# A change to a kernel

A Trainium2 kernel in Tile. Each change is traced through the code before it is run; then its result is given, and at the end why.

## The inputs

From the reference program:

~~~python
D_MODEL = 1024
BATCH = 1
SEQ = 512
DEPTH = 1
HEAD_DIM = 64
MIX_WIDTH = D_MODEL
N_HEADS_A = (MIX_WIDTH // 2) // HEAD_DIM
N_HEADS_B = (MIX_WIDTH // 2) // HEAD_DIM
D_NOPE = HEAD_DIM
D_ROPE = HEAD_DIM // 2
KV_RANK = 2 * HEAD_DIM
V_DIM = HEAD_DIM
IDX_HEADS = 8
IDX_DIM = HEAD_DIM
TOPK_MAX = 256
Q_BLOCK = 128
DILATED_PATTERNS = ((128, 1), (512, 4), (2048, 16))
CROSS_HEADS = 4
CROSS_HEAD_DIM = D_MODEL // CROSS_HEADS
MEM_TOKENS = 256
D_FF = 4 * D_MODEL
ROPE_THETA = 10000.0
NORM_EPS = 1e-6
IN_SIZES = (N_HEADS_A * D_NOPE,
            N_HEADS_A * D_ROPE,
            KV_RANK,
            D_ROPE,
            IDX_HEADS * IDX_DIM,
            IDX_DIM,
            IDX_HEADS,
            3 * N_HEADS_B * HEAD_DIM)
IN_COLS = 512 + 256 + 128 + 32 + 512 + 64 + 8 + 1536 if D_MODEL == 1024 else int(np.sum(IN_SIZES))
DEPTH_2 = 2
GRID_W = 64
CTX_LEN = 256
MIX_WIDTH_2 = D_MODEL
S5_WIDTH = (3 * MIX_WIDTH_2) // 4
S5_H = 16
S5_P = 64
CONV_K = 3
def setup_inputs(seed=0):
    out = dict(first_inputs(seed))
    for name, value in second_inputs(seed + 1).items():
        if name != "x":
            out[name + "_2"] = value
    return out
def setup_inputs(seed=0):
    import zlib
    import numpy as np
    out = dict(_drawn_inputs(seed))
    spreads = {}
    factors = {'norm_mix_g': 3.369,
     'kv_norm_g': 8.0,
     'norm_cross_g': 8.0,
     'norm_mem_g': 8.0,
     'norm_mlp_g': 3.66,
     'norm_final_g': 3.396,
     'ctx_2': 64.0,
     'c_ctx_2': 64.0,
     'norm_g_2': 8.0,
     'ada_b_2': 3.788,
     's5_lam_re_2': 64.0,
     's5_lam_im_2': 38.976,
     's5_log_step_2': 55.712,
     's5_b_re_2': 48.64,
     's5_b_im_2': 45.264,
     's5_c_re_2': 51.76,
     's5_c_im_2': 54.728,
     's5_d_2': 7.582,
     's5_glu_w_2': 2.945,
     's5_glu_b_2': 42.579,
     'pool_scale_2': 40.98,
     'final_g_2': 7.983}
    for name, (base, spread) in spreads.items():
        noise = np.random.default_rng([zlib.crc32(name.encode()), seed]).standard_normal(out[name].shape)
        drawn = base * np.exp(spread * noise) if base else spread * noise
        out[name] = __import__('jax').numpy.asarray(drawn.astype(out[name].dtype))
    for name, factor in factors.items():
        out[name] = (out[name] * factor).astype(out[name].dtype)
    return out
~~~

## The kernel

This version passes the check below. Parts that the changes do not touch are left out, as marked.

~~~python
import math
from itertools import chain
import numpy as np
import concourse.bass as bass
import concourse.tile as tile
from concourse import bacc, mybir
from concourse._compat import with_exitstack
from concourse.bass_utils import run_bass_kernel_spmd
from concourse.masks import make_identity
F32 = mybir.dt.float32
F32R = mybir.dt.float32r
AF = mybir.ActivationFunctionType
OP = mybir.AluOpType
AX = mybir.AxisListType
PSUM = bass.MemoryType.PSUM
S = 512
# ... lines 17 to 20 left out
def shape_constants():
# ... lines 22 to 56 left out
    for g, win in enumerate((2, 4, 8, 16)):
        m = np.zeros((S, S))
        for q in range(S):
            lo, hi = max(q - win // 2, 0), min(q + win // 2, S)
# ... lines 61 to 68 left out
class Net:
# ... lines 70 to 75 left out
    def setup(self):
# ... lines 77 to 83 left out
        self.ps = P("ps", 1, space=PSUM)
# ... lines 85 to 93 left out
    def b8(self, name, shape, dtype=F32, pool=None):
        return (pool or self.big).tile(list(shape), dtype, tag="b8", name=self.nm(name))
    def wload(self, src, nk, cols, tile=None, parts=1):
# ... lines 97 to 104 left out
        for j in range(parts):
            u = slice(j * nk // parts, (j + 1) * nk // parts)
# ... lines 107 to 112 left out
            for k in range(u.start, u.stop, m):
                k = slice(k, min(k + m, u.stop))
# ... lines 115 to 117 left out
    def bank(self, tag, bufs):
        return self.ps.tile([128, 512], F32, tag=tag, bufs=bufs, name=self.nm(tag))
    def mm(self):
        return self.bank("mm", 3)
    def trp(self):
        return self.bank("tr", 2)
# ... lines 124 to 137 left out
    def mm3(self, out, ks, first=True, final=True):
        nc = self.nc
        n = len(ks)
        for i, ((lh, ll), (rh, rl)) in enumerate(ks):
# ... lines 142 to 159 left out
    def tok(self, hT, w, i, c, evac):
        wh, wl = w
        n = wh.shape[2]
        p = self.mm()[:, :n]
        t = slice(i * 128, i * 128 + 128)
        self.mm3(p, [((h[:, t], l[:, t]), (wh[:, k], wl[:, k])) for k, (h, l) in enumerate(hT)])
        self.flush()
        evac(i, c, n, p)
    def gemm_ch(self, hT, W, cols, evac, first=0, ready=()):
# ... lines 169 to 172 left out
        for g, parts in groups:
            ws = [ready[n] if n < len(ready) else self.wload(W, nk, cols[n]) for n in g]
            self.step()
            for q in range(parts):
                t = slice(q * nt // parts, (q + 1) * nt // parts)
                for n, (wh, wl) in zip(g, ws):
                    for m in range(wh.shape[2] // 128):
                        p = self.mm()[:, :nt // parts]
                        u = slice(m * 128, m * 128 + 128)
                        self.mm3(p, [((wh[:, k, u], wl[:, k, u]), (h[:, t], l[:, t])) for k, (h, l) in enumerate(hT)])
                        self.flush()
                        evac(cols[n][0] + m * 128, t, p)
    def gemm_wide(self, hT, W, cols, evac, blocks=range(NB), then=None, ready=(), hold=False):
# ... lines 186 to 190 left out
        def part(p, i, q, w):
            t = slice(i * 128, i * 128 + 128)
# ... lines 193 to 195 left out
        for c in cols:
            n = c[1] - c[0]
            if then and c is cols[-1]:
                ws = [load(c, q) for q in range(2)]
                self.step()
                for i in blocks:
                    p = self.mm()[:, :n]
# ... lines 203 to 207 left out
            ps = {}
            for q in range(2):
                w = load(c, q)
                self.step()
                for i in blocks:
                    if q == 0:
                        ps[i] = (self.bank("pv", 1) if i == 3 else self.mm())[:, :n]
                    part(ps[i], i, q, w)
                    if q == 1:
                        evac(i, c[0], n, ps[i])
        if then and not hold:
            self.flush(True)
    def row(self, ap, dst, queue=None):
        (queue or self.nc.gpsimd).dma_start(dst, bass.AP(tensor=ap.tensor, offset=ap.offset, ap=[[0, 128], [1, dst.shape[1]]]))
        return dst
# ... lines 223 to 230 left out
    def new_T(self, what, nk=8, nt=S, pool=None):
        per = 2048 // nt
        g = [(self.b8(what + "h", (128, per, nt), F32R, pool), self.b8(what + "l", (128, per, nt), F32R, pool))
             for _ in range(nk // per)]
        return g, [(h[:, k], l[:, k]) for h, l in g for k in range(per)]
    def to_T(self, h, parts, i, perm=False):
        nc = self.nc
        t = slice(i * 128, i * 128 + 128)
        per = parts[0][0].shape[1]
        nk = per * len(parts)
        for k0 in range(0, nk, 4):
            p = self.trp().rearrange("p (k t) -> p k t", t=128)
            for k in range(4):
                nc.tensor.transpose(p[:, k], h[:, (k0 + k) * 128:(k0 + k + 1) * 128], self.ident)
            hi, lo = parts[k0 // per]
            k = k0 % per
# ... lines 247 to 266 left out
    def rope(self, src, dst, cos, sin, nh, d):
# ... lines 268 to 276 left out
        nc.vector.tensor_add(dst, a, b)
# ... lines 278 to 281 left out
    def tr(self, srcs, dst, vec=False):
# ... lines 283 to 285 left out
        for k, s in enumerate(srcs):
            nc.tensor.transpose(p[:m, k], s, self.ident)
        if vec:
            nc.vector.tensor_copy(dst, p[:m])
        else:
            nc.scalar.activation(dst, p[:m], AF.Copy)
    def proj(self):
# ... lines 293 to 295 left out
        ts = [slice(i * 128, i * 128 + 128) for i in range(NB)]
# ... lines 297 to 314 left out
        self.kaT = [self.b8("kaT", (128, 4, 512)) for _ in range(2)]
        self.qaT = [self.b8("qaT", (128, 4, 512)) for _ in range(2)]
        self.kbT = self.b8("kbT", (128, 4, 512), pool=self.big2)
        self.qbT = self.b8("qbT", (128, 4, 512), pool=self.big2)
        self.va = self.b8("va", (128, NB, 512), pool=self.big2)
        self.vb = self.b8("vb", (128, NB, 512), pool=self.big2)
        qk = [self.b8("qk", (128, 16, 128), F32R) for _ in range(2)]
# ... lines 322 to 352 left out
        def e_idx(i, c, n, p):
# ... lines 354 to 359 left out
            def late():
# ... lines 361 to 363 left out
                for b in range(2):
                    u, v = slice(64 * b, 64 * b + 64), slice(64 - 64 * b, 128 - 64 * b)
# ... lines 366 to 381 left out
        def e_b(dst, base):
            def f(i, c, n, p):
# ... lines 384 to 387 left out
                self.after(1, lambda: self.tr([t[:, :128], t[:, 128:]], dst[:, h0 // 2:h0 // 2 + 2, ts[i]], vec=bool(i % 2)))
# ... lines 389 to 402 left out
        for a in range(4):
            p = self.mm()
# ... lines 405 to 408 left out
        for i in range(NB):
            p = self.mm()
            nc.tensor.matmul(p, ckvT[:, ts[i]], wuv.rearrange("p h v -> p (h v)"), start=True, stop=True)
            nc.scalar.activation(self.va[:, i], p, AF.Copy)
        def e_qr(i, c, n, p):
            t = self.t4k("qr")[:, :256]
            self.rope(R3(sbuf(p, n), 32), R3(t, 32), c32[i], s32[i], 8, 32)
            def late():
# ... lines 417 to 419 left out
                for k in range(2):
                    for q in range(4):
                        dst, src = self.qaT[k][64:96, q, ts[i]], pp[q * 32:q * 32 + 32, k]
                        if q % 2:
                            nc.vector.tensor_copy(dst, src)
                        else:
                            nc.scalar.activation(dst, src, AF.Copy)
# ... lines 427 to 436 left out
    def index(self, i, qi, acc):
# ... lines 438 to 440 left out
        for h in range(8):
            p = self.bank("sc", 2)[:, :w]
# ... lines 443 to 469 left out
    def attend(self, i, kind):
        nc = self.nc
        w = (i + 1) * 128
        ts = slice(i * 128, i * 128 + 128)
        o = []
        def weights(hp):
            es = []
            for b in range(2):
                h = 2 * hp + b
                p = self.bank("sc", 2)[:, :w]
                u = slice(64 * b, 64 * b + 64)
# ... lines 481 to 488 left out
        def turn(es):
            pt = self.t4k("pt")
            for b, e in enumerate(es):
# ... lines 492 to 494 left out
                dst = pt[:, b * 512:b * 512 + w]
                if b:
                    nc.vector.tensor_copy(dst, pp[:, :w])
                else:
                    nc.scalar.activation(dst, pp[:, :w], AF.Copy)
            return pt
        def values(hp, pt):
            if hp == 0:
                o.append(self.bank("pv", 1).rearrange("p (h t) -> p h t", t=128))
# ... lines 504 to 530 left out
    def mem_path(self):
        nc, A = self.nc, self.A
        self.kcT = [self.b8("kcT", (128, 8, 256), F32R, self.big2) for _ in range(2)]
        self.vc = self.b8("vc", (128, 2, 1024), pool=self.big2)
# ... lines 535 to 539 left out
    def cross(self):
# ... lines 541 to 552 left out
        op.append((self.b8("och", (128, 4, 512), F32R, self.big2), self.b8("ocl", (128, 4, 512), F32R)))
# ... lines 554 to 557 left out
        def weights(i, h):
            ts = slice(i * 128, i * 128 + 128)
            p = self.bank("sc", 2)[:, :256]
# ... lines 561 to 569 left out
        def values(i, h, pt):
            ts = slice(i * 128, i * 128 + 128)
            if h % 2 == 0:
                o[0] = self.bank("pv", 1).rearrange("p (k t) -> p k t", t=128)
# ... lines 574 to 594 left out
        self.up0 = self.wload(A["w_up"][0], 8, (0, 256), tile=self.b8)
# ... lines 596 to 635 left out
    def ada(self):
# ... lines 637 to 647 left out
        for g in range(6):
# ... lines 649 to 671 left out
            def late(g=g, part=part, vs=vs, acc=acc, bt=bt, gt=gt):
                n = 64 * len(vs)
                p = self.bank("sc", 2)
                for v in vs:
                    for q in range(2):
                        u = slice(64 * v + 32 * q, 64 * v + 32 * q + 32)
                        nc.tensor.matmul(p[u], ones, acc[v][:, q * 512:q * 512 + 512], start=True, stop=True,
                                         tile_position=(0, u.start))
# ... lines 680 to 688 left out
    def chunk_major(self, p, UC, m0, n):
        nc = self.nc
        for m in range(128 // n):
            dst = UC[:n, :, m0 + m]
            src = p[m * n:(m + 1) * n].rearrange("p (g h) -> p g h", h=16)
            if m % 2:
                nc.vector.tensor_copy(dst, src)
            else:
                nc.scalar.activation(dst, src, AF.Copy)
# ... lines 698 to 705 left out
    def s5_inputs(self, hT, w, u, ctx):
        nc = self.nc
        n, nb = (32, 2) if ctx else (64, NB)
        UC = self.b8("UC", (128, 16, 8, 16))
# ... lines 710 to 725 left out
        V = nc.vector
# ... lines 727 to 736 left out
        V.tensor_scalar(n, n, 127.0, 8388608.0, op0=OP.add, op1=OP.mult)
        i = r.bitcast(mybir.dt.int32)
        V.tensor_copy(i, n)
        two = i.bitcast(F32)
# ... lines 741 to 743 left out
    def s5_load(self):
# ... lines 745 to 748 left out
        for r, ap in enumerate((A["s5_b_re_2"], A["s5_b_im_2"])):
# ... lines 750 to 755 left out
        for r, ap in enumerate((A["s5_c_re_2"], A["s5_c_im_2"])):
            yield
            for q0 in (0, 3):
                t = self.ptile("c")
# ... lines 760 to 765 left out
                    nc.tensor.transpose(p[:, q * 128:(q + 1) * 128], t[:, q * 128:(q + 1) * 128], self.ident)
                nc.scalar.activation(cp[:, r, q0 * 128:q0 * 128 + 384], p, AF.Copy, scale=(-1.0 if r else 1.0))
        self.ds = ds = self.pp.tile([128, 12], F32, tag="ds", bufs=1, name="ds")
        nc.vector.memset(ds, 0.0)
        dap = A["s5_d_2"]
        for q in range(4):
            for o in range(3):
                nc.sync.dma_start(ds[32 * q:32 * q + 16, o * 4:(o + 1) * 4],
                                  bass.AP(tensor=dap.tensor, offset=dap.offset + o * 256 + (q % 2) * 128 + (q // 2) * 16,
                                          ap=[[1, 16], [32, 4]]))
    def s5_tables(self):
        nc, A = self.nc, self.A
        V = nc.vector
        N = 48
        lre, lim, st, x1, x2, x3, x4, nr, ni, sn, s2, e1, kr, ki, den, dr = [
            t[:N, k * 128:(k + 1) * 128] for t in [self.ptile("tab") for _ in range(4)] for k in range(4)]
        for ap, dst in ((A["s5_lam_re_2"], lre), (A["s5_lam_im_2"], lim)):
            for q in range(6):
                nc.sync.dma_start(dst[q * 8:(q + 1) * 8].rearrange("l (g p) -> l g p", g=2),
                                    bass.AP(tensor=ap.tensor, offset=ap.offset + 1024 * q, ap=[[64, 8], [512, 2], [1, 64]]))
        ap = A["s5_log_step_2"]
        for q in range(6):
            nc.sync.dma_start(st[q * 8:(q + 1) * 8, 0:2],
                                bass.AP(tensor=ap.tensor, offset=ap.offset + 16 * q, ap=[[1, 8], [8, 2]]))
        V.tensor_copy(st[:, 2:4], self.exp(st[:, 0:2], [t[:, 0:2] for t in (x1, x2, x3, x4)], False))
        sb = st[:, 2:4][:, :, None].to_broadcast([N, 2, 64])
        R = lambda t: t.rearrange("p (g q) -> p g q", g=2)
        th = s2
        V.tensor_mul(R(th), R(lim), sb)
        V.tensor_mul(R(kr), R(lre), sb)
        yield
        V.tensor_copy(e1, self.exp(kr, (x1, x2, x3, x4), True))
        V.tensor_scalar(x1, th, 1.0 / (2 * math.pi), 12582912.0, op0=OP.mult, op1=OP.add)
        V.tensor_scalar(x1, x1, -12582912.0, None, op0=OP.add)
        c1, c2 = 6.28125, 0.0019340515136718750
        c3 = 2 * math.pi - c1 - c2
        for c in (c1, c2, c3):
            V.scalar_tensor_tensor(th, x1, -c, th, op0=OP.mult, op1=OP.add)
        V.tensor_scalar(th, th, -3.1415925, 3.1415925, op0=OP.max, op1=OP.min)
        nc.scalar.activation(sn, th, AF.Sin)
        nc.scalar.activation(x2, th, AF.Sin, scale=0.5)
        V.tensor_mul(x2, x2, x2)
        V.tensor_scalar(x2, x2, -2.0, None, op0=OP.mult)
        yield
        V.scalar_tensor_tensor(x3, x2, 1.0, e1, op0=OP.add, op1=OP.mult)
        V.tensor_add(nr, x3, x2)
        V.scalar_tensor_tensor(ni, e1, 1.0, sn, op0=OP.add, op1=OP.mult)
        V.tensor_mul(den, lre, lre)
        V.tensor_mul(dr, lim, lim)
        V.tensor_add(den, den, dr)
        V.reciprocal(dr, den)
        V.tensor_mul(kr, nr, lre)
        V.tensor_mul(x3, ni, lim)
        V.tensor_add(kr, kr, x3)
        V.tensor_mul(kr, kr, dr)
        V.tensor_mul(ki, ni, lre)
        V.tensor_mul(x3, nr, lim)
        V.tensor_sub(ki, ki, x3)
        V.tensor_mul(ki, ki, dr)
        V.tensor_scalar(nr, nr, 1.0, None, op0=OP.add)
        p = self.trp()
        for k, t in enumerate((nr, ni, kr, ki)):
            nc.tensor.transpose(p[:, k * 48:(k + 1) * 48], t, self.ident[:N, :N])
        yield
        pw = self.pp.tile([128, 864], F32, tag="pw", bufs=1, name="pw")[:, :864].rearrange("p (r e n) -> p r e n", r=2, e=9)
        kap = self.pp.tile([128, 2, 48], F32, tag="kap", bufs=1, name="kap")
        V.memset(pw[:, 0, 0], 1.0)
        V.memset(pw[:, 1, 0], 0.0)
        V.tensor_copy(pw[:, :, 1], p[:, :96].rearrange("p (r n) -> p r n", r=2))
        V.tensor_copy(kap, p[:, 96:192].rearrange("p (r n) -> p r n", r=2))
        t = self.ptile("pow")
        for n, e in ((1, 1), (2, 2), (4, 4)):
            src, by = pw[:, :, 1:1 + n], pw[:, :, e:e + 1].to_broadcast([128, 2, n, 48])
            w = n * 48
            u, v = [t[:, q * 192:q * 192 + w].rearrange("p (n g) -> p n g", n=n) for q in range(2)]
            V.tensor_mul(u, src[:, 0], by[:, 0])
            V.tensor_mul(v, src[:, 1], by[:, 1])
            V.tensor_sub(pw[:, 0, e + 1:e + 1 + n], u, v)
            V.tensor_mul(u, src[:, 0], by[:, 1])
            V.tensor_mul(v, src[:, 1], by[:, 0])
# ... lines 846 to 858 stand in the diff
            V.tensor_mul(a, re, re)
            V.tensor_mul(x, im, im)
            V.tensor_sub(a, a, x)
            V.scalar_tensor_tensor(c, re, 2.0, im, op0=OP.mult, op1=OP.mult)
            V.tensor_scalar(b, c, -1.0, None, op0=OP.mult)
            re, im = a, c
        return pw, kap
    def s5_matrices(self, pw, kap):
        nc, A = self.nc, self.A
        V = nc.vector
        self.WinD = self.dram.tile([128, 24, 2, 2, 128], F32, name="WinD")
        self.ED = self.dram.tile([128, 24, 2, 2, 128], F32, name="ED")
        self.WD = self.dram.tile([48, 16, 240], F32, name="WD")
        pp = self.ptile
        bb, cp = self.bb, self.cp
        v3 = lambda t: t[:, :384].rearrange("p (n h) -> p n h", h=16)
        for q0 in (0, 3):
            b0, b1 = [v3(bb[:, r, q0 * 128:]) for r in range(2)]
            t0, t1 = v3(pp("tmp")), v3(pp("tmp"))
            kb = [kap[:, r, q0 * 8:q0 * 8 + 24, None].to_broadcast([128, 24, 16]) for r in range(2)]
            V.tensor_mul(t0, b1, kb[1])
            V.tensor_mul(t1, b0, kb[1])
            V.tensor_mul(b0, b0, kb[0])
            V.tensor_mul(b1, b1, kb[0])
            V.tensor_sub(b0, b0, t0)
            V.tensor_add(b1, b1, t1)
        yield
        z0 = self.pp.tile([128, 12, 16], F32, tag="z0", bufs=1, name="z0")
        ds = self.ds
        for q in range(4):
            u = slice(32 * q, 32 * q + 32)
            V.tensor_mul(z0[u], self.ident[u, None, 32 * q:32 * q + 16].to_broadcast([32, 12, 16]),
                         ds[u, :, None].to_broadcast([32, 12, 16]))
        def cmul(e0, step, b, q, l0, n, minus):
            add, sub = (V.tensor_sub, V.tensor_add) if minus else (V.tensor_add, V.tensor_sub)
            lam, B, dst = [], [], []
            c0 = q * 8 + l0
            for r in range(2):
                a = pw[:, r, :, c0:c0 + 4].rearrange("p e l -> p l e")
                a = a[:, :, e0:e0 + n] if step > 0 else a[:, :, e0 - n + 1:e0 + 1][:, :, ::-1]
                lam.append(a[:, :, :, None].to_broadcast([128, 4, n, 16]))
                a = b[:, r, c0 * 16:c0 * 16 + 64].rearrange("p (l h) -> p l h", h=16)
                B.append(a[:, :, None, :].to_broadcast([128, 4, n, 16]))
            for im in range(2):
                o, t = [pp("cm")[:, :4 * n * 16].rearrange("p (l k h) -> p l k h", k=n, h=16) for _ in range(2)]
                V.tensor_mul(o, lam[0], B[im])
                V.tensor_mul(t, lam[1], B[1 - im])
                (sub if im else add)(o, o, t)
                dst.append(o)
            return dst
        for d in (1, 0):
            for o in range(3):
                q = 3 * d + o
                for l0 in (0, 4):
                    gl = slice(o * 8 + l0, o * 8 + l0 + 4)
                    w4 = cmul(0 if d else 7, 1 if d else -1, bb, q, l0, 8, True)
                    e4 = cmul(8 if d else 0, -1 if d else 1, cp, q, l0, 9, False)
                    yield
                    for r, w in enumerate(w4):
                        st = pp("wst")[:, :512]
                        p = self.trp()
                        for l in range(4):
                            nc.tensor.transpose(p[:, l * 128:(l + 1) * 128], w[:, l].rearrange("p k h -> p (k h)"), self.ident)
                        nc.scalar.activation(st, p, AF.Copy)
# ... lines 923 to 929 stand in the diff
                            for s in range(4):
                                g = s % 2
                                l = 2 * m + s // 2
                                u = slice(64 * g, 64 * g + 64)
                                n0 = (q * 8 + l0 + l) * 16
                                nc.tensor.matmul(p[32 * s:32 * s + 32, m], bb[u, r, n0:n0 + 32],
                                                 e4[r][u, l, 1 - k0:9 - k0].rearrange("p k h -> p (k h)"),
                                                 start=(r == 0), stop=(r == 1), tile_position=(64 * g, 32 * s))
                    st = pp("lag")[:, :256].rearrange("p (l n) -> p l n", l=2)
                    nc.scalar.activation(st, p, AF.Copy)
                    zl = slice(o * 4 + l0 // 2, o * 4 + l0 // 2 + 2)
                    if d:
                        V.tensor_add(z0[:, zl], p[:, :, 112:], z0[:, zl])
                    else:
                        V.tensor_add(st[:, :, 0:16], p[:, :, 0:16], z0[:, zl])
                    n0, n1 = (0, 112) if d else (112, 240)
                    for s in range(4):
                        g0 = o * 16 + (s % 2) * 8 + l0 + s // 2
                        nc.sync.dma_start(self.WD[g0:g0 + 3:2, :, n0:n1].rearrange("l h n -> h l n"),
                                          st[32 * s:32 * s + 16, :, :n1 - n0])
    def vectors(self):
        nc, A = self.nc, self.A
        t = self.t4k("vecs")[:32, :128]
        nc.gpsimd.dma_start(t[0:12], A["conv_w_2"][0].rearrange("k (a p) -> (k a) p", p=128))
        nc.gpsimd.dma_start(t[12:16], A["pool_scale_2"].rearrange("o (a p) -> (o a) p", p=128))
        nc.gpsimd.dma_start(t[16:22], A["s5_glu_b_2"].rearrange("o (a p) -> (o a) p", p=128))
        p = self.trp()
        nc.tensor.transpose(p[:, :22], t[:22], self.ident[:22, :22])
        v = self.const.tile([128, 22], F32, name="vecs")
        nc.vector.tensor_copy(v, p[:, :22])
        self.conv_w, self.pool_s, self.glu_b = v[:, 0:12], v[:, 12:16], v[:, 16:22]
    def prep(self):
        with self.tc.tile_pool(name="pp", bufs=7) as self.pp:
            yield from self.s5_load()
            tables = yield from self.s5_tables()
            yield
            yield
            yield from self.s5_matrices(*tables)
    def ptile(self, name):
        return self.pp.tile([128, 576], F32, tag="pp", name=self.nm(name))
    def nat(self, src, hi, lo):
        f = lambda a: a.rearrange("p (c k) -> p k c", k=8)
        return src.rearrange("p (k c) -> p k c", k=8), f(hi), f(lo)
    def gated(self, gate):
        nc = self.nc
        def f(i, c, n, p):
            t = self.t4k("gt")[:, :n]
            nc.vector.tensor_mul(t, p, gate[:, c:c + n])
            nc.vector.tensor_add(self.x[i][:, c:c + n], t, self.x[i][:, c:c + n])
        return f
    def even_in(self, aT, ws):
        nc, A = self.nc, self.A
        V = nc.vector
        W = A["even_w_in_2"][0]
        gf, G, shift = self.rows
        hp, hT = self.new_T("hl")
        def latent(i):
            x = self.x[i]
            r = self.rms(x, D, self.t4k("junk"))
            pos = self.t4k("pos")
            nc.sync.dma_start(pos, A["k_pos"][i * 128:(i + 1) * 128])
            V.scalar_tensor_tensor(x, x, r, gf, op0=OP.mult, op1=OP.mult)
            V.tensor_add(x, x, pos)
            self.norm_T(x, G, hp, i, shift, perm=True, wait=5)
        self.gemm_tok(aT, A["w_down"][0][7 * 512:], cols(0, D, 512), self.add_to_x, last=2, then=latent, hold=True)
        U = [self.b8("U", (128, 16, 128)) for _ in range(3)]
        ws = ws + [self.wload(W, 8, (512, 768))]
        for ctx, h in ((True, self.cT), (False, hT)):
            for w, u in zip(ws, U):
                self.s5_inputs(h, w, u, ctx)
            self.flush(True)
        return hT, U
    def even(self, hT, U, vpool):
        nc, A = self.nc, self.A
        V = nc.vector
        W = A["even_w_in_2"][0]
        St = vpool.tile([128, 96, 2, 2, 24], F32, name="St")
        fl = St.rearrange("p s d r g -> p (s d r g)")
        def steps(d, j0, dj, n, g0, gn, swap):
            a = ((95 - j0) * 96 + 48 if d else j0 * 96) + g0
            ap = [list(fl.ap[0]), [-96 * dj if d else 96 * dj, n], [-24 if swap else 24, 2], [1, gn]]
            return bass.AP(tensor=fl.tensor, offset=fl.offset + a + (24 if swap else 0), ap=ap)
        def tree(g0, gn):
            mt = [self.t4k("tree"), self.t4k("tree")]
            for lev in range(5):
                h = 1 << lev
                n = 16 // h
                for d in range(2):
                    m1, m2 = mt[d][:, :4 * n * gn].rearrange("p (k m r g) -> k p m r g", k=2, m=n, r=2)
                    to = lambda t: t.to_broadcast([128, n, 2, gn])
                    if lev:
                        P3 = self.s5P[:, lev - 1, :, d * 24 + g0:d * 24 + g0 + gn]
                        a, b = to(P3[:, None, 0:1]), to(P3[:, None, 1:3])
                    else:
                        a, b = [to(t[:, None, d, :, g0:g0 + gn]) for t in (self.s5A, self.s5B)]
                    dst = steps(d, 2 * h - 1, 2 * h, n, g0, gn, False)
                    V.tensor_mul(m1, a, steps(d, h - 1, 2 * h, n, g0, gn, False))
                    V.tensor_mul(m2, b, steps(d, h - 1, 2 * h, n, g0, gn, True))
                    V.tensor_add(m1, m1, dst)
                    V.tensor_add(dst, m1, m2)
        for gp in range(24):
            o, l = divmod(gp, 8)
            if gp % 2 == 0:
                win = self.t4k("win").rearrange("p (j d r n) -> p j d r n", j=2, d=2, r=2)
                nc.sync.dma_start(win, self.WinD[:, gp:gp + 2])
            p = self.bank("sc", 2)[:, :384].rearrange("p (r n) -> p r n", r=4)
# ... lines 1036 to 1042 stand in the diff
                V.tensor_copy(dst, p)
            else:
                nc.scalar.activation(dst, p, AF.Copy)
        tree(0, 16)
        tree(16, 8)
        def at(d, j, swap=False):
            a = (95 - j) * 96 + 48 if d else j * 96
            ap = [list(fl.ap[0]), [-24, 2] if swap else [24, 2], [1, 24]]
            return bass.AP(tensor=fl.tensor, offset=fl.offset + a + (24 if swap else 0), ap=ap)
        mt = self.const.tile([128, 192], F32, name="scan").rearrange("p (d m r g) -> d m p r g", d=2, m=2, r=2)
        with self.behind(3000):
            for j in range(32, 96):
                for d in range(2):
                    V.tensor_mul(mt[d][0], self.s5A[:, d], at(d, j - 1))
                for d in range(2):
                    V.tensor_mul(mt[d][1], self.s5B[:, d], at(d, j - 1, swap=True))
                for d in range(2):
                    V.tensor_add(mt[d][0], mt[d][0], at(d, j))
                for d in range(2):
                    V.tensor_add(at(d, j), mt[d][0], mt[d][1])
        sz = [self.b8("sz", (128, 4, 512)) for _ in range(2)]
        def e_z(c, ts, p):
            k = (c - D) // 128
            nc.scalar.activation(sz[k // 4][:, k % 4], p, AF.Silu)
        ub = [self.t4.tile([128, NB, 256], F32R, tag="t4", name=self.nm("ub")) for _ in range(2)]
        def e_ub(i, c, n, p):
            t = self.t4k("ubf")[:, :n]
            nc.scalar.activation(t, p, AF.Copy)
            self.split(t, ub[0][:, i], ub[1][:, i])
        self.gemm_tok(hT, W, [(768, 1024)], e_ub)
        zc = cols(D, 2 * D, 256)
        self.gemm_ch(hT, W, zc[3:] + zc[:3], e_z)
        Ts = []
        for o in range(3):
            T = self.b8("T", (128, 16, 128))
            for k in range(8):
                src = bass.AP(tensor=self.WD.tensor, offset=self.WD.offset + o * 16 * 3840 + (7 - k) * 16,
                              ap=[[240, 16], [3840, 16], [1, 128]])
                nc.sync.dma_start(T[k * 16:(k + 1) * 16], src)
            Ts.append(T)
        yf = [self.t4.tile([128, 2, 512], F32R, tag="t4", name=self.nm("yf")) for _ in range(2)]
        fw = self.t4k("fw")
        fb, cc = fw[:, 0:256].rearrange("p (m n) -> p m n", m=2), fw[:, 256:512]
        nc.gpsimd.memset(fb, 0.0)
        nc.gpsimd.dma_start(cc, A["k_chan"])
        for g in range(4):
            q = slice(64 * (g % 2), 64 * (g % 2) + 64)
            nc.gpsimd.dma_start(fb[q, g // 2, q], A["fnet_w_2"][0, g])
        p = self.trp()
        for tr in range(2):
            for m in range(2):
                k = 2 * tr + m
                nc.tensor.matmul(p[:, k * 128:(k + 1) * 128], cc[:, tr * 128:(tr + 1) * 128], fb[:, m], start=True, stop=True)
        w12 = fw[:, 512:1024]
        nc.scalar.activation(w12, p, AF.Copy)
        minus = fw[:, 256:512]
        nc.scalar.activation(minus, p[:, 256:], AF.Copy, scale=-1.0)
        pq = []
        for a, b in ((0, 258), (258, 514)):
            wh, wl = self.wload(A["k_dft"], 4, (a, b))
            t = self.t4k("pq")[:, :2 * (b - a)].rearrange("p (m n) -> p m n", m=2)
            for m in range(2):
                p = self.mm()[:, :b - a]
                u = slice(m * 128, m * 128 + 128)
                self.mm3(p, [((ub[0][:, i, u], ub[1][:, i, u]), (wh[:, i], wl[:, i])) for i in range(NB)])
                nc.scalar.activation(t[:, m], p, AF.Copy)
            pq.append(t)
        for m in range(2):
            u = slice(m * 128, m * 128 + 128)
            t = self.t4k("fy")[:, :512]
            tk = t.rearrange("p (k c) -> p k c", k=8)
            cp = lambda dst, src: nc.scalar.activation(dst, src, AF.Copy)
            p = self.mm()[:, :258]
            nc.tensor.matmul(p, w12[:, u], pq[0][:, m], start=True, stop=False)
            nc.tensor.matmul(p[:, :256], w12[:, 256:][:, u], pq[1][:, m], start=False, stop=True)
            cp(tk[:, :, 0:32], p[:, :256].rearrange("p (k c) -> p k c", k=8))
            cp(t[:, 32:33], p[:, 256:257])
            p = self.mm()[:, :256]
            nc.tensor.matmul(p, w12[:, u], pq[0][:, m, :256], start=True, stop=False)
            nc.tensor.matmul(p, minus[:, u], pq[1][:, m], start=False, stop=True)
            cp(tk[:, 1:, 32:][:, ::-1, ::-1], p[:, 32:].rearrange("p (k c) -> p k c", k=7))
            cp(t[:, 33:64][:, ::-1], p[:, 1:32])
            V.tensor_mul(t, t, sz[1][:, 2 + m])
            self.split(*self.nat(t, yf[0][:, m], yf[1][:, m]))
        YCs = []
        for o, T in enumerate(Ts):
            YCs.append(self.t4k("YC").rearrange("p (k l h) -> p k l h", k=8, h=16))
            for l0 in (0, 4):
                p = self.bank("sc", 2).rearrange("p (l n) -> p l n", l=4)
                for l in range(4):
                    for g in range(2):
                        k = 8 * g + l0 + l
                        nc.tensor.matmul(p[64 * g:64 * g + 64, l], U[o][:, k, 32:96], T[:, k], start=True, stop=True)
                nc.scalar.activation(YCs[o][:, :, l0:l0 + 4].rearrange("p k l h -> p l k h"),
                                     p.rearrange("p l (k h) -> p l k h", h=16), AF.Copy)
        gate = self.row(self.adaD[0, 2 * D:3 * D], self.t4k("gate"))
        self.gemm_tok([(yf[0][:, m], yf[1][:, m]) for m in range(2)], A["even_w_out_2"][0][768:], cols(0, D, 512), self.gated(gate))
        ga = []
# ... lines 1141 to 1162 stand in the diff
                for k0 in (0, 4):
                    p = self.trp()
                    for k in range(4):
                        nc.tensor.transpose(p[:, k * 128:(k + 1) * 128], YC[:, k0 + k].rearrange("p l h -> p (l h)"), self.ident)
                    nc.scalar.activation(g_o.rearrange("p (g k c) -> p k g c", g=2, k=8)[:, k0:k0 + 4],
                                         p.rearrange("p (k g c) -> p k g c", k=4, g=2), AF.Gelu_apprx_tanh)
            self.after(1, late)
        self.flush()
        gT = []
        (gh, gl), = self.new_T("ga", nk=4)[0]
        gh2, gl2 = [self.t4.tile([128, 2, 512], F32R, tag="t4", name=self.nm("ga")) for _ in range(2)]
        for o, (hi, lo) in enumerate(((gh[:, 0:2], gl[:, 0:2]), (gh[:, 2:4], gl[:, 2:4]), (gh2, gl2))):
            self.split(ga[o].rearrange("p (g t) -> p g t", g=2), hi, lo)
            gT += [(hi[:, g], lo[:, g]) for g in range(2)]
            for k in (2 * o, 2 * o + 1):
                z = sz[k // 4][:, k % 4]
                V.tensor_mul(z, z, ga[o][:, (k % 2) * 512:(k % 2) * 512 + 512])
        yp, yT = self.new_T("y", nk=8)
        def e_glu(c, ts, p):
            k = c // 128
            t = self.t4k("sg")[:, :512]
            nc.scalar.activation(t, p, AF.Sigmoid, bias=self.glu_b[:, k:k + 1])
            V.tensor_mul(t, t, sz[k // 4][:, k % 4])
            hi, lo = yp[k // 4]
            self.split(*self.nat(t, hi[:, k % 4], lo[:, k % 4]))
        self.gemm_ch(gT, A["s5_glu_w_2"][0], cols(0, 768, 256), e_glu)
        return yT[:6], gate
    def odd(self, ye, gate, big3):
        nc, A = self.nc, self.A
        V = nc.vector
        W = A["odd_w_in_2"][0]
        ws = [self.wload(W[:512], 4, (0, 512), tile=lambda *a: self.b8(*a, pool=big3))]
        G, shift = self.ada_rows(0, 1)
        hp, hT = self.new_T("h2")
        self.gemm_wide(ye, A["even_w_out_2"][0][:768], cols(0, D, 512), self.gated(gate),
                       then=lambda i: self.norm_T(self.x[i], G, hp, i, shift, wait=2))
        u = self.b8("pu", (128, NB, 512), pool=big3)
        def e_u(i, c, n, p):
            nc.scalar.activation(u[:, i, c:c + n], p, AF.Copy)
        self.gemm_wide(hT, W, [(0, 512)], e_u, ready=ws)
        sz = [self.b8("sz", (128, 4, 512), pool=big3 if k else None) for k in range(2)]
        def e_z(c, ts, p):
            k = (c - 2048) // 128
            nc.scalar.activation(sz[k // 4][:, k % 4], p, AF.Silu)
        self.gemm_ch(hT, W, cols(2048, 3072, 256), e_z)
        yp, yT = self.new_T("y2", nk=4)
        yp2, yT2 = self.new_T("y2", nk=4, pool=big3)
        pw = self.t4k("poolw")[:, :512].rearrange("p (g n) -> p g n", g=4)
        nc.gpsimd.dma_start(pw, A["pool_w_2"][0].rearrange("g c d -> c g d"))
        for g in range(4):
            kp = self.t4k("band")[:, :576].rearrange("p (i n) -> p i n", i=NB)
            nc.gpsimd.dma_start(kp, A["k_pool"].rearrange("p (i g n) -> p i g n", i=NB, g=4)[:, :, g])
            p = self.mm()
            for i in range(NB):
                c0, c1 = max(i * 128 - 8, 0), min(i * 128 + 136, S)
                o = c0 - (i * 128 - 8)
                nc.tensor.matmul(p[:, c0:c1], u[:, i, g * 128:(g + 1) * 128], kp[:, i, o:o + c1 - c0],
                                 start=(i == 0), stop=(i == NB - 1), skip_group_check=True)
            t = self.t4k("pool")
            nc.scalar.activation(t[:, :512], p, AF.Copy)
            self.flush()
            def late(g=g, t=t):
                p = self.mm()
                nc.tensor.matmul(p, pw[:, g], t[:, :512], start=True, stop=True)
                V.scalar_tensor_tensor(t[:, 512:], p, self.pool_s[:, g:g + 1], sz[0][:, g], op0=OP.mult, op1=OP.mult)
                self.split(t[:, 512:], yp[0][0][:, g], yp[0][1][:, g])
            self.after(1, late)
        cg = self.b8("cg", (128, 4, 512))
        cv = self.b8("cv", (128, 4, 512))
        def e_c(c, ts, p):
            nc.scalar.activation(cg[:, c // 128 - 4], p, AF.Copy)
        def e_x(c, ts, p):
            k = c // 128 - 8
            t = self.t4k("conv")
            o = cv[:, k]
            V.memset(t[:, 0:1], 0.0)
            V.memset(t[:, 513:514], 0.0)
            V.tensor_mul(t[:, 1:513], p, cg[:, k])
            w = lambda j: self.conv_w[:, 4 * j + k:4 * j + k + 1]
            nc.scalar.activation(o, t[:, 1:513], AF.Copy, scale=w(1))
# ... lines 1243 to 1256 left out
    def finish(self, i, g):
# ... lines 1258 to 1261 left out
        for k, u in enumerate((slice(0, 512), slice(512, D))):
# ... lines 1263 to 1266 left out
        for u in (slice(0, 512), slice(512, D)):
            nc.vector.scalar_tensor_tensor(t[:, u], x[:, u], r, g[:, u], op0=OP.mult, op1=OP.mult)
            nc.sync.dma_start(self.A["out"][0, i * 128:(i + 1) * 128, u], t[:, u])
    def run(self):
# ... lines 1271 to 1279 left out
        with tc.tile_pool(name="st", bufs=1) as vpool:
# ... lines 1281 to 1303 left out
~~~

## The check

Each version is built for the chip and then run in the instruction-level simulator with its race detector on. The run must end, and the outputs must be finite and agree with the reference within bounds. A version can fail by a data race, a semaphore race, a deadlock, NaN or inf, wrong values, a read of memory that it has not written, or a refusal by the build. The simulator fills memory that was never written with NaN and refuses most reads of bytes that still belong to an earlier tile. Tile gives a tile its slot at its first write; tiles of one tag take their slots in the order in which the code first writes them, while other ready work may be reordered; a deadlock over slots is found when the kernel is built.

## Change 1, to the kernel above

~~~diff
--- before.py
+++ after.py
@@ -846,13 +846,17 @@
             V.tensor_add(pw[:, 1, e + 1:e + 1 + n], u, v)
         self.s5A = self.const.tile([128, 2, 2, 24], F32, name="s5A")
         self.s5B = self.const.tile([128, 2, 2, 24], F32, name="s5B")
-        l8 = pw[:, :, 8].rearrange("p r (d g) -> p r d g", d=2)
+        sw = self.ptile("sw")[:, :96].rearrange("p (r n) -> p r n", r=2)
+        V.tensor_copy(sw[:, :, 0::2], pw[:, :, 8, 0::2])
+        for u, v in ((slice(0, 64), slice(64, 128)), (slice(64, 128), slice(0, 64))):
+            V.tensor_copy(sw[u, :, 1::2], pw[v, :, 8, 1::2])
+        l8 = sw.rearrange("p r (d g) -> p r d g", d=2)
         for r in range(2):
             V.tensor_copy(self.s5A[:, :, r], l8[:, 0])
         V.tensor_scalar(self.s5B[:, :, 0], l8[:, 1], -1.0, None, op0=OP.mult)
         V.tensor_copy(self.s5B[:, :, 1], l8[:, 1])
         self.s5P = self.t4k("s5P")[:, :576].rearrange("p (j r n) -> p j r n", j=4, r=3)
-        re, im = pw[:, 0, 8], pw[:, 1, 8]
+        re, im = sw[:, 0], sw[:, 1]
         x = t[:, :48]
         for j in range(4):
             a, b, c = (self.s5P[:, j, k] for k in range(3))
@@ -923,7 +927,10 @@
                         nc.sync.dma_start(self.WinD[:, gl, d, r], st.rearrange("p (l n) -> p l n", n=128))
                     k0 = 0 if d else 1
                     for r in range(2):
-                        nc.sync.dma_start(self.ED[:, gl, d, r], e4[r][:, :, k0:k0 + 8].rearrange("p l k h -> p l (k h)"))
+                        e = e4[r][:, :, k0:k0 + 8].rearrange("p l k h -> p l (k h)")
+                        nc.sync.dma_start(self.ED[:, gl.start:gl.stop:2, d, r], e[:, 0::2])
+                        for u, v in ((slice(0, 64), slice(64, 128)), (slice(64, 128), slice(0, 64))):
+                            nc.sync.dma_start(self.ED[u, gl.start + 1:gl.stop:2, d, r], e[v, 1::2])
                     p = self.bank("sc", 2)[:, :256].rearrange("p (l n) -> p l n", l=2)
                     for m in range(2):
                         for r in range(2):
@@ -1036,7 +1043,8 @@
             for d in range(2):
                 for r in range(2):
                     for g in range(2):
-                        nc.tensor.matmul(p[64 * g:64 * g + 64, 2 * d + r], win[:, gp % 2, d, r, 64 * g:64 * g + 64],
+                        u = 64 * (g ^ gp % 2)
+                        nc.tensor.matmul(p[u:u + 64, 2 * d + r], win[:, gp % 2, d, r, 64 * g:64 * g + 64],
                                          U[o][:, 8 * g + l, 32 * d:32 * d + 96], start=True, stop=True)
             dst = St[:, :, :, :, gp].rearrange("p s d r -> p (d r) s")
             if gp % 2 and gp < 16:
@@ -1141,22 +1149,22 @@
         for o in range(3):
             YC = YCs[o]
             for l0 in (0, 4):
-                p = self.bank("sc", 2).rearrange("p (l n) -> p l n", l=4)
-                for j in range(4):
-                    l = l0 + j
-                    gp = o * 8 + l
-                    if j == 0:
-                        E = self.b8("E", (128, 4, 2, 2, 128))
-                        nc.sync.dma_start(E, self.ED[:, gp:gp + 4])
+                ps = [b[:, :256].rearrange("p (l n) -> p l n", l=2) for b in (self.bank("sc", 2), self.mm())]
+                E = self.b8("E", (128, 4, 2, 2, 128))
+                nc.sync.dma_start(E, self.ED[:, o * 8 + l0:o * 8 + l0 + 4])
+                for j0 in (0, 2):
                     for d in range(2):
                         s0 = 1 if d else 31
                         for r in range(2):
-                            for g in range(2):
-                                q = slice(64 * g, 64 * g + 64)
-                                nc.tensor.matmul(p[q, j], St[q, s0:s0 + 64, d, r, gp], E[q, j, d, r],
-                                                 start=(d == 0 and r == 0), stop=(d == 1 and r == 1))
-                dst = YC[:, :, l0:l0 + 4].rearrange("p k l h -> p l k h")
-                V.tensor_add(dst, p.rearrange("p l (k h) -> p l k h", h=16), dst)
+                            for j in (j0, j0 + 1):
+                                for g in range(2):
+                                    q = slice(64 * (g ^ j % 2), 64 * (g ^ j % 2) + 64)
+                                    nc.tensor.matmul(ps[j % 2][64 * g:64 * g + 64, j // 2], St[q, s0:s0 + 64, d, r, o * 8 + l0 + j], E[q, j, d, r],
+                                                     start=(d == 0 and r == 0), stop=(d == 1 and r == 1),
+                                                     tile_position=(q.start, 64 * g), skip_group_check=True)
+                for b, q in enumerate(ps):
+                    dst = YC[:, :, l0 + b:l0 + 4:2].rearrange("p k l h -> p l k h")
+                    V.tensor_add(dst, q.rearrange("p l (k h) -> p l k h", h=16), dst)
             self.flush()
             ga.append(self.t4k("ga"))
             def late(g_o=ga[o], YC=YC):
~~~

### Trace

1. The diff, hunk by hunk.
 - Hunk 1 (`s5_tables`): a new `ptile("sw")` (tag "pp", 7 slots), viewed as [128, 2, 48]. Its even columns copy `pw[:, :, 8]` in place, and its odd columns exchange the partition halves. `l8`, `re` and `im` now read `sw`, so `s5A`, `s5B` and `s5P` change.
 - Hunk 2 (`s5_matrices`): one DMA into `self.ED` becomes three, with a half exchange for odd pairs.
 - Hunk 3 (`even`): the output partition start becomes `u = 64 * (g ^ gp % 2)`.
 - Hunk 4 (`even`): one "sc" bank becomes one "sc" and one "mm" bank of 256 columns each. The loops are reordered, operand halves are exchanged for odd `j`, `tile_position` is explicit, and two `tensor_add` replace one.

2. Hunk 1, shapes and indices. `pw` is (p, r=2, e=9, n=48). `pw[:, :, 8, 0::2]` is [128, 2, 24] and so is `sw[:, :, 0::2]`. `1::2` over 48 gives 1, 3, ..., 47, again 24. A step whose span is not a multiple appears in the kept line `self.WD[g0:g0 + 3:2, ...]`, which yields two rows, so the count rounds up. Does n's parity equal gp's? n = 24d + gp with gp = 8o + l, and 24d is even, so yes.

3. Hunk 1, writes before reads. The first copy writes even columns on all 128 partitions. The second, u=0..63 from v=64..127, writes odd columns on the low half, and the third does the high half. That is 24 + 24 columns on every partition, for both r, so `l8` reads 96 written words. The copies have one input and start partitions 0 or 64. Each lane reads one half and writes the other; `chunk_major` has the same form, `src = p[m * n:...]` into `UC[:n]` with n=64 on VectorE, though its source is PSUM. The Trainium skill's Vector engine page describes start quadrants of input and output separately, each against those of earlier instructions, and makes a difference from them a hold, not an error. Its hang clause needs two SBUF tensor inputs in different quadrants, and a copy has one.

4. Hunk 1, slot lifetimes. Can `sw` lack one of the seven slots? The four "tab" tiles end at the transposes of `nr, ni, kr, ki`. "pow" is live through `x = t[:, :48]`. `sw` is read by the `s5A`/`s5B` copies and in trip j=0; then `re, im = a, c` moves to `s5P`. Live at that point: "pow" and `sw`, 2 of 7. Neither needs a later "pp" tile to be released. The pool's size is unchanged, as `sw` shares the tag. No cycle.

5. Hunk 1, arithmetic. At j=0, `a = re*re - im*im` and `c = 2*re*im` go lane by lane, so the swapped arrangement carries to all four `s5P` levels. `x` is in "pow", not in `sw`, so nothing overwrites `re` or `im`. In odd columns, half s now holds the power of group half s^1.

6. Hunk 2. `gl` starts at o*8 + l0, which is even. For o=0, l0=0: `ED[:, 0:4:2]` gets pairs 0 and 2 from `e[:, 0::2]`, [128, 2, 128] each side; `ED[u, 1:4:2]` gets pairs 1 and 3 from `e[v, 1::2]`, [64, 2, 128]. Last trip, o=2, l0=4: gl=20..24, evens 20, 22, odds 21, 23. All four pairs on all partitions are written once, with no overlap among the three DMAs. `ED` is DRAM, so its first dim carries no partition rule, and the SBUF side takes its partitions from dim 0 (`v`) alone. Could `e4` be recycled under the extra DMAs? It is a "cm" tile, whose release depends on all its accessors, these DMAs among them. The later read `nc.sync.dma_start(E, self.ED[:, ...])` is of a tile from `self.dram`, so the writes are tracked and waited on.

7. Is another consumer of `pw`, `bb` or `e4` broken by the exchange? `cmul` reads `pw`, which is not altered. The lag matmuls use `bb[u, r, ...]` and `e4[r][u, ...]` with matching natural halves. `WinD` comes from `w4` in natural order; its columns 64g..64g+63 are group g. All stay consistent, since the exchange touches only `sw` and `ED`.

8. Hunk 3. Precedence gives `g ^ (gp % 2)`. gp=0: g=0 to partition 0, g=1 to 64. gp=1: g=0 to 64, g=1 to 0. gp=23: the same as gp=1. K is 128, M is 64, N is 96, and the output spans u..u+63 of [128, 4, 96] fp32, 1536 bytes, in one bank. Both halves are still written for each 2d+r before `St[..., gp]` takes the whole 128 partitions. The `first_mm` clear covers the bank on the two quadrants written, and every group there is a single matmul, so nothing accumulated is lost.

9. The scan. `tree` multiplies `s5P`/`s5A`/`s5B` at column d*24 + g against `St` at the same g, per partition. For odd gp both hold group s^1 on half s. The sequential loop to j=95 uses `self.s5A[:, d]` the same way. No operation mixes partitions, so each group's recurrence keeps its own coefficient. Does the final reader undo the swap?

10. Hunk 4, operands. `q = slice(64 * (g ^ j % 2), ...)`. For j=1, g=0: q=64..127; `St` there holds group 0 of an odd pair, and `E[64:128, 1]` holds what was on 0..63, group 0. The output goes to `ps[1][0:64, 0]`, group 0's rows in `YC`. For j=3, g=1: q=0..63, holding group 1 in both, output `ps[1][64:128, 1]`. For j=2 nothing is exchanged. o*8 + l0 is even, so j's parity is the pair's. The answer to step 9 is yes.

11. Hunk 4, tile positions. K=64 and M=64; row = `q.start`, where both operands start, and column = `64 * g`, where the output starts. That is the skill's TensorE rule for a tile position. The four positions (0,0), (64,64), (64,0), (0,64) are all 64-aligned quarters of the array.

12. Hunk 4, accumulation flags. In bank `ps[0]`, trip j0=0: j=0 receives (d,r) = (0,0) with start, then (0,1), (1,0), and (1,1) with stop. j=1 interleaves but goes to `ps[1]`. Only then does j0=2 start j=2 in `ps[0]`. Its `first_mm` clears bits on the bank's quadrants, and the PSUM page says bits and not data, so j=0's finished columns 0..127 stay. g=0 and g=1 write quadrants 0-1 and 2-3, separate zero regions. Thus one open group per bank and quadrant, at every trip.

13. Could different row tiles collide? The PSUM page records error 1004 when TensorE writes from different row tiles meet in one bank × quadrant. `ps[0]`: quadrants 0-1 come only from row 0, quadrants 2-3 only from row 64. `ps[1]`: quadrants 0-1 only from row 64, 2-3 only from row 0. The split by `j % 2` keeps each bank × quadrant on one row tile, including across j0. The vendor guide's wider sentence forbids different row tiles in one bank, but the page's measured collision is per quadrant, and the removed loop already put row tiles 0 and 64 in one bank at differing quadrants. A reused slot waits for the read of the former tile.

14. Hunk 4, evacuation. b=0: `YC[:, :, l0:l0+4:2]` is l0, l0+2 and meets j//2 = 0, 1 of `ps[0]`. b=1: l0+1, l0+3 meets `ps[1]`. Both sides are [128, 2, 8, 16], one input in PSUM and one in SBUF, the output fp32 in SBUF on the same elements as its input. All 256 columns were written. Reusing the name `q` for a bank is harmless, since the next inner loop rebinds it.

15. Slots in PSUM. Tags are mm 3, tr 2, sc 2, pv 1, eight banks, unchanged. The new "mm" tile waits for the scan, and later "mm" tiles queue behind it. The preceding `gemm_tok` evacuates in `tok` right after its matmuls, and the following `gemm_ch` needs `ga` anyway. `late` uses only `trp`. The new tile needs no later "mm" bank for its release, so there is no cycle. `E` stays 8192 bytes under "b8", in the same order.

16. Weighing. No fault was found. The riskiest new access is the pair of crossed-row-tile matmuls writing `ps[j % 2]`, together with the reordered start flags; it is closed by `ps[j % 2][64 * g:64 * g + 64, j // 2]`, which keeps one row tile and one open group per bank × quadrant. The half exchange agrees across `sw`, `ED`, `u` and `q`. Left-out lines could hold another reader of `s5A` or `St`, but none is printed. The forecast is a pass.

Verdict before the run: it passes the check (chance of passing: 91 in 100).

### Result

The version passed the check. It also gave the right result on a Trainium2 chip.

## Why change 1 passed

A near version failed with a data race:

~~~text
PsumBankConflict: PSUM bank conflict (core 0): PE WRITE(sc_1678_10872) and the earlier PE WRITE(sc_1678_10872) both use PSUM bank 5, partitions 0-31, and nothing orders them: the earlier instruction is PE instruction #5821 and engine PE is only synchronized with PE instructions through #5812. PSUM collision: two Tensor Engine matmuls from different row tiles (stationary operands at SBUF partitions 0 and 64, tiling mode 64x64) write the same PSUM bank quadrant (partitions 0-63 and 0-63) without ordering. The PE array runs different row tiles of one tiling mode concurrently; on trn2 this is NRT error 1004 (PSUM_COLLISION) at 4 or more fp32 columns per matmul and silently wrong sums at 1-2 colu [cut]
~~~

From that version to this one:

~~~diff
--- before.py
+++ after.py
@@ -1150,5 +1150,5 @@
             YC = YCs[o]
             for l0 in (0, 4):
-                p = self.bank("sc", 2).rearrange("p (l n) -> p l n", l=4)
+                ps = [b[:, :256].rearrange("p (l n) -> p l n", l=2) for b in (self.bank("sc", 2), self.mm())]
                 E = self.b8("E", (128, 4, 2, 2, 128))
                 nc.sync.dma_start(E, self.ED[:, o * 8 + l0:o * 8 + l0 + 4])
@@ -1160,9 +1160,10 @@
                                 for g in range(2):
                                     q = slice(64 * (g ^ j % 2), 64 * (g ^ j % 2) + 64)
-                                    nc.tensor.matmul(p[64 * g:64 * g + 64, j], St[q, s0:s0 + 64, d, r, o * 8 + l0 + j], E[q, j, d, r],
+                                    nc.tensor.matmul(ps[j % 2][64 * g:64 * g + 64, j // 2], St[q, s0:s0 + 64, d, r, o * 8 + l0 + j], E[q, j, d, r],
                                                      start=(d == 0 and r == 0), stop=(d == 1 and r == 1),
                                                      tile_position=(q.start, 64 * g), skip_group_check=True)
-                dst = YC[:, :, l0:l0 + 4].rearrange("p k l h -> p l k h")
-                V.tensor_add(dst, p.rearrange("p l (k h) -> p l k h", h=16), dst)
+                for b, q in enumerate(ps):
+                    dst = YC[:, :, l0 + b:l0 + 4:2].rearrange("p k l h -> p l k h")
+                    V.tensor_add(dst, q.rearrange("p l (k h) -> p l k h", h=16), dst)
             self.flush()
             ga.append(self.t4k("ga"))
~~~

The riskiest place is the readout in `even`. For odd `j` the operands start at the other partition half, through `q = slice(64 * (g ^ j % 2), ...)`, while the output stays at `64 * g`. Adjacent pairs therefore reach the same output quadrants from row tiles 0 and 64.

`ps[j % 2][64 * g:64 * g + 64, j // 2]` keeps this right. Bank `ps[0]` takes partitions 0-63 only from row tile 0 and 64-127 only from row tile 64; `ps[1]` takes the reverse.

The near version wrote both parities to `p[64 * g:64 * g + 64, j]` in one "sc" bank. Its message names row tiles 0 and 64 writing partitions 0-63 unordered. The deciding rule, in the message and on the Trainium skill's PSUM page, is that two row tiles of one tiling mode may not write one bank × quadrant unordered.

By the same page the single bank had a second fault, not run: `j0 + 1` starts its group while `j0` is open, clearing its bits, so the next matmul of `j0` would overwrite. Two banks remove that too.

The half exchange is consistent: `sw` for the recurrence, crossed `ED` writes, `u = 64 * (g ^ gp % 2)` for `St`, and `q` to undo it.

The trace in hindsight. The forecast was right. Step 13 decided it, giving one row tile per bank and quadrant, with step 12 closing the interleaved start flags. The recounted numbers hold: 24 odd columns in `1::2`, 1536 bytes for [4, 96] fp32, pairs 20 to 23 in the last `ED` trip, and eight PSUM banks. Step 13 set the vendor guide's bank-wide ban beside the measured quadrant rule; the checker's pass and the right result on the chip agree with the quadrant reading for this kernel. Step 16 left open another reader of `s5A` or `St` in the left-out lines, and the right values settle that none is broken.

To carry over. When a change moves matmul operands to another partition half or interleaves accumulation groups, list for each PSUM bank × quadrant which row tile writes it and which group is open, and allow no two row tiles of one tiling mode to write it unordered and no two open groups that both use `first_mm`.
